# A change to a kernel

A Trainium2 kernel in raw Bass. Each change is traced through the code before it is run; then its result is given, and at the end why.

## The inputs

From the reference program:

~~~python
D_MODEL = 1024
BATCH = 1
SEQ = 1024
DEPTH = 2
RET_HEADS = 4
RET_DK = 128
RET_DV = 256
RET_CHUNK = 128
RET_QK_W = RET_HEADS * RET_DK
RET_V_W = RET_HEADS * RET_DV
DN_HEADS = 8
DN_DK = 128
DN_DV = 128
DN_CHUNK = 64
DN_QK_W = DN_HEADS * DN_DK
DN_V_W = DN_HEADS * DN_DV
CONV_K = 4
CONV_W = 2 * DN_QK_W + DN_V_W
ROPE_BASE = 10000.0
EPS = 1e-6
SPLITS = (RET_QK_W, RET_QK_W, RET_V_W, RET_V_W,
          DN_QK_W, DN_QK_W, DN_V_W, DN_V_W, DN_HEADS, DN_HEADS,
          D_MODEL, D_MODEL)
IN_W = sum(SPLITS)
kernel_name = "hybrid_retention_gated_deltanet_parallel"
_drawn_inputs = setup_inputs
def setup_inputs(seed: int = 0) -> dict:
    key = jax.random.key(seed)
    ks = jax.random.split(key, 12)
    f32 = jnp.float32
    x = jax.random.normal(ks[0], (BATCH, SEQ, D_MODEL), f32)
    norm_gain = 1.0 + 0.02 * jax.random.normal(ks[1], (DEPTH, D_MODEL), f32)
    w_in = jax.random.normal(ks[2], (DEPTH, D_MODEL, IN_W), f32) * D_MODEL ** -0.5
    conv_w = jax.random.normal(ks[3], (DEPTH, CONV_K, CONV_W), f32) * CONV_K ** -0.5
    a_log = jnp.log(jax.random.uniform(ks[4], (DEPTH, DN_HEADS), f32, 1.0, 16.0))
    dt = jnp.exp(jax.random.uniform(ks[5], (DEPTH, DN_HEADS), f32, np.log(1e-3), np.log(1e-1)))
    dt_bias = dt + jnp.log(-jnp.expm1(-dt))
    dn_norm_gain = 1.0 + 0.02 * jax.random.normal(ks[6], (DEPTH, DN_DV), f32)
    w_up_ret = jax.random.normal(ks[7], (DEPTH, RET_V_W, D_MODEL), f32) * RET_V_W ** -0.5
    w_up_dn = jax.random.normal(ks[8], (DEPTH, DN_V_W, D_MODEL), f32) * DN_V_W ** -0.5
    w_out = jax.random.normal(ks[9], (DEPTH, D_MODEL, D_MODEL), f32) * D_MODEL ** -0.5
    final_gain = 1.0 + 0.02 * jax.random.normal(ks[10], (D_MODEL,), f32)
    return {"x": x, "norm_gain": norm_gain, "w_in": w_in, "conv_w": conv_w, "a_log": a_log,
            "dt_bias": dt_bias, "dn_norm_gain": dn_norm_gain, "w_up_ret": w_up_ret,
            "w_up_dn": w_up_dn, "w_out": w_out, "final_gain": final_gain}
def setup_inputs(seed=0):
    import zlib
    import numpy as np
    out = dict(_drawn_inputs(seed))
    spreads = {}
    factors = {'dn_norm_gain': 6.295, 'final_gain': 2.92}
    for name, (base, spread) in spreads.items():
        noise = np.random.default_rng([zlib.crc32(name.encode()), seed]).standard_normal(out[name].shape)
        drawn = base * np.exp(spread * noise) if base else spread * noise
        out[name] = __import__('jax').numpy.asarray(drawn.astype(out[name].dtype))
    for name, factor in factors.items():
        out[name] = (out[name] * factor).astype(out[name].dtype)
    return out
~~~

## The kernel

This version passes the check below. Parts that the changes do not touch are left out, as marked.

~~~python
from contextlib import ExitStack
import numpy as np
import concourse.bass as bass
from concourse import mybir
F32 = mybir.dt.float32
F32R = mybir.dt.float32r
ALU = mybir.AluOpType
ACT = mybir.ActivationFunctionType
P = 128
D_MODEL, SEQ, DEPTH = 1024, 1024, 2
KT = D_MODEL // P
HALF = 512
NHALF = SEQ // HALF
CPH = HALF // P
NCH = SEQ // P
RH, RDV = 4, 256
# ... lines 17 to 24 left out
BASE = 16
NB = P // BASE
LEVELS = [16, 32, 64]
NLV = len(LEVELS)
LVW = P // 2
STAGES = 6
LOW_POOL, LOW_VECTOR = (0, 2, 4, 6), (1, 3, 5, 7)
LVC = LVW + 2
LV0 = P - BASE
# ... lines 34 to 44 left out
C_ID, C_ONE, C_UP, C_NT, C_NL, C_BD, C_LV = 0, P, 2 * P, 3 * P, 4 * P, 5 * P, 6 * P
C_E = C_LV + (NLV - 1) * LVW
C_ALL = C_E + BASE
ROW_CONV, ROW_NG, ROW_DN = 0, 96, 104
ROWS = 105
ARENA = 29984
O_ALL_AT = 13312
HIGH_AT = O_ALL_AT + KT * SEQ
# ... lines 53 to 56 left out
        self.sem, self.per = handle, per
    def after(self, t, k):
        return t * self.per + (self.per + k)
def constants():
    i = np.arange(P)
    row, col = i[:, None], i[None, :]
    parts = [row == col, row <= col, np.where(col >= row, 0.0, -1e30), np.where(row > col, 0.0, -1e30),
# ... lines 64 to 70 stand in the diff
    inv = np.power(np.float32(10000.0), -np.arange(half, dtype=np.float32) / np.float32(half)).astype(np.float32)
    ang = (np.arange(SEQ, dtype=np.float32)[:, None] * inv[None, :]).astype(np.float32).T
    cos, sin = np.cos(ang), np.sin(ang)
    rope = np.stack([np.concatenate([cos, cos]), np.concatenate([-sin, sin])], 1).astype(np.float32)
    ret = np.zeros((RH, P, 2 * P + 2), np.float64)
    for h in range(RH):
        lg = np.log1p(-(2.0 ** (-5 - h)))
        ret[h, :, 0:P] = np.where(col >= row, np.exp(np.maximum(col - row, 0) * lg), 0) * DK ** -0.5
        ret[h, :, P:2 * P] = np.exp((col + 1.0) * lg)
        ret[h, :, 2 * P] = np.exp((P - 1 - i) * lg) * DK ** -0.5
        ret[h, :, 2 * P + 1] = np.exp(P * lg)
    return {"masks": masks, "rope": rope.reshape(P, 2 * SEQ), "ret": ret.astype(np.float32)}
UNIT_BLOCKS = {"first": "QVDR", "even": "KZQ", "odd": "VDR", "even_last": ("Z", "rk", "rq"), "odd_last": ("rv0", "rv1")}
def unit_schedule(kind):
# ... lines 85 to 87 left out
    def at(n, *step):
        slots[n].append(step)
# ... lines 90 to 99 left out
    def begin(n, d, between=()):
# ... lines 101 to 105 left out
        at(n + 2, "nl", d)
    if first:
# ... lines 108 to 116 left out
        at(10, "nl", 0)
# ... lines 118 to 124 left out
        at(18, "firsts", 0)
# ... lines 126 to 242 left out
def build(nc, x, norm_gain, w_in, conv_w, a_log, dt_bias, dn_gain, w_up_ret, w_up_dn, w_out, final_gain,
          masks, rope, ret, out):
    ctx = ExitStack()
    with ctx:
        def sb(name, shape, dt=F32):
            return ctx.enter_context(nc.sbuf_tensor(name, shape, dt))
        def signal(name, per):
            s = Signal(ctx.enter_context(nc.semaphore(name)), per)
            signals.append(s)
# ... lines 252 to 255 left out
        act_hi = sb("act_hi", [P, KT, SEQ], F32R)
        act_lo = sb("act_lo", [P, KT, SEQ], F32R)
# ... lines 258 to 260 left out
        mk = sb("mk", [P, C_ALL])
# ... lines 262 to 268 left out
        arena = sb("arena", [P, ARENA])
        ident, upper, ones = mk[:, C_ID:C_ID + P], mk[:, C_UP:C_UP + P], mk[:, C_ONE:C_ONE + P]
        def lower(ap, i):
            return ap.rearrange("p (g w s) -> p g w s", w=2, s=LEVELS[i])[:, :, 1, :]
        def bcast4(ap):
            return ap.unsqueeze(1).to_broadcast([P, CPH, P])
# ... lines 275 to 277 left out
        o_all = nc.alloc_sbuf_tensor_at("o_all", [P, KT, SEQ], F32, offset=arena_at + 4 * O_ALL_AT)
        def ar(name, shape, dt=F32):
            n = int(np.prod(shape[1:]))
# ... lines 281 to 283 left out
            if dt is F32:
                v = arena[:, a:a + n]
# ... lines 286 to 292 left out
        raw = ar("raw", [P, 2, SEQ + 4])
# ... lines 294 to 296 left out
        kqv = ar("kqv", [P, 3, SEQ])
        gate_t = ar("gate_t", [P, 2, HALF])
        sq = ar("sq", [P, HALF])
        sz = ar("sz", [P, SEQ])
# ... lines 301 to 304 left out
        dect, xx, gd = (ar(n, [P, CPH, P]) for n in ("dect", "xx", "gd"))
        decl = [ar(f"decl{i}", [P, CPH, P]) for i in range(2)]
        nl = decl
        on = gd
        kc, kd, vb, aT, qd, xT = ([ar(n, [P, CPH, P]) for _ in range(2)] for n in ("kc", "kd", "vb", "aT", "qd", "xT"))
        lb = ar("lb", [P, CPH, BASE * BASE])
        vv = ar("vv", [P, CPH, LVW])
        xs, xm = vv[:, 0, :].rearrange("p (c i) -> p c i", c=CPH), vv[:, 1, :].rearrange("p (c i) -> p c i", c=CPH)
# ... lines 313 to 320 left out
        plan(HIGH_AT)
        rope_t = ar("rope_t", [P, 2, SEQ])
        swap_at = place["at"]
        swap = ar("swap", [P, 2, HALF])
        rkq = ar("rkq", [P, 2, SEQ])
        xc = arena[:, place["at"] + SEQ:place["at"] + SEQ + CPH * LVW + 2]
        rvt_hi = ar("rvt_hi", [P, NCH, RDV], F32R)
# ... lines 328 to 333 stand in the diff
        rcon = ar("rcon", [P, 2 * P + 2])
        def parts(name, at):
            plan(at)
            hi = ar(f"{name}_hi", [P, CPH, P], F32R)
            lo_at = place["at"]
            whole = ar(name, [P, CPH, P])
            plan(lo_at)
            return whole, hi, ar(f"{name}_lo", [P, CPH, P], F32R)
        rqd, rqd_hi, rqd_lo = parts("rqd", rt_at)
        rsc, rsc_hi, rsc_lo = parts("rsc", swap_at)
        plan()
        rth = ar("rth", [P, 2, HALF])
        rsz = ar("rsz", [P, 2, SEQ])
        ron_at = place["at"]
        ron = ar("ron", [P, CPH, RDV])
        rkd, rkd_hi, rkd_lo = parts("rkd", ron_at)
# ... lines 350 to 361 left out
        o_hi = ar("o_hi", [P, KT, SEQ], F32R)
# ... lines 363 to 368 left out
        o_lo = ar("o_lo", [P, KT, SEQ], F32R)
        plan()
        ssq0, diag0 = (ar(n, [P, HALF]) for n in ("ssq0", "diag0"))
        plan(2 * SEQ)
        w_raw2 = ar("w_raw2", [P, KT, P])
        fg_row = ar("fg_row", [P, D_MODEL])
        plan(5 * SEQ + 8)
# ... lines 376 to 378 left out
        assert place["at"] <= KT * SEQ, place
        plan(KT * SEQ + 4 * HALF)
        hfull = ar("hfull", [P, HBUF, HALF])
        prow = arena[0:ROWS, place["at"]:place["at"] + P]
# ... lines 383 to 392 left out
        ba = arena[0:32, place["at"]:place["at"] + SEQ]
        place["at"] += SEQ
        btk = ar("btk", [P, NCH, 16])
        sp = ar("sp", [P, 4, NCH * DH])
        rows8 = arena[0:DH, place["at"]:place["at"] + SEQ]
        place["at"] += SEQ
        dense_ps = ctx.enter_context(nc.psum_tensor("dense_ps", [P, 2, HALF], F32))
        wk = [ctx.enter_context(nc.psum_tensor(f"work{n}", [P, HALF], F32)) for n in range(6)]
        w_from = (w_raw, w_raw2)
        out_banks = [[wk[n][:, :], wk[n + 1][:, :]] for n in (0, 2, 4, 0, 2, 4, 0)]
        out_banks.append([dense_ps[:, 1, :], dense_ps[:, 0, :]])
# ... lines 404 to 431 left out
        zeros_ok = signal("halo_and_level_zeros", 2)
# ... lines 433 to 463 left out
        nl_ok, sv_s = signal("neg_l_ready", 1), signal("solve_steps", 2 * BASE - 2)
        l_st, l_in = signal("l_blocks_stored", 16 * NB), signal("l_blocks_loaded", 32)
        xs_ok = signal("solve_start_ready", 1)
        x_ok = signal("x_ready", NLV)
# ... lines 468 to 525 left out
        def _(eng):
# ... lines 527 to 550 left out
            def bias_vectors(at):
                eng.dma_start(abias[:, 0, :], dt_bias[at].unsqueeze(0).to_broadcast([P, DH])).then_inc(b_in.sem, 16)
                eng.dma_start(abias[:, 1, :], a_log[at].unsqueeze(0).to_broadcast([P, DH])).then_inc(b_in.sem, 16)
# ... lines 554 to 559 left out
            eng.dma_start(mk[:, C_UP:C_ALL], masks[:, P:C_ALL - P]).then_inc(const2_in, 16)
# ... lines 561 to 565 left out
            for l in range(DEPTH):
# ... lines 567 to 583 left out
                def l_store(u, half):
                    t = (l * (2 * DH) + u)
                    eng.wait_ge(nl_ok.sem, nl_ok.after(t, 1))
                    eng.wait_ge(l_in.sem, l_in.after(t, 0))
                    for a in range(NB if u else NB // 2):
                        seg = slice(BASE * a, BASE * (a + 1))
                        eng.dma_start(l_dram[a].rearrange("c i k -> i c k"), nl[half][seg, :, seg]).then_inc(l_st.sem, 16)
# ... lines 591 to 649 left out
                for i in range(NHALF * KT):
# ... lines 651 to 656 left out
                    elif i == 4:
                        eng.dma_start(fg_row, final_gain.unsqueeze(0).to_broadcast([P, D_MODEL])).then_inc(x0_stored, 16)
# ... lines 659 to 692 left out
        def _(eng):
            for s in signals[0::5]:
                eng.sem_inc(s.sem, s.per)
            def turn(bank, blocks):
                for c, src in enumerate(blocks):
                    mm = eng.transpose(wk[bank][:, c * P:(c + 1) * P], src, ident)
                return mm
            def dense_pieces(g, slot, hi, lo, inc=1, ready=None, halves=range(NHALF), bank=None, order=None):
                for b in halves:
                    seg = slice(b * HALF, (b + 1) * HALF)
                    to = b if bank is None else bank
                    for k in range(KT):
                        if k == 0:
                            if b == halves[0]:
                                eng.wait_ge(w_lo_ok.sem, w_lo_ok.after(g, 1))
                            eng.wait_ge(dense_free[to].sem, dense_free[to].after(g if order is None else order, 0))
# ... lines 709 to 715 left out
                        mm = eng.matmul(dense_ps[:, to, :], w_lo[:, slot, k, :], hi[:, k, seg],
                                        start=False, stop=(k == KT - 1))
                        if k == KT - 1:
                            mm.then_inc(dense_ok[to].sem, inc)
# ... lines 720 to 723 left out
            def v_pieces(g, h):
                hi, lo = v_weights(h)
                eng.wait_ge(w_lo_ok.sem, w_lo_ok.after(g + 1, 1))
                for i in range(NCH // 2):
                    eng.wait_ge(dense_free[i % 2].sem, dense_free[i % 2].after(g + i // 2, 0))
                    for a in range(2):
                        tok = slice((2 * i + a) * P, (2 * i + a + 1) * P)
                        dst = dense_ps[:, i % 2, a * RDV:(a + 1) * RDV]
                        for k in range(KT):
                            eng.matmul(dst, act_hi[:, k, tok], hi[:, k, :], start=(k == 0), stop=False)
                            eng.matmul(dst, act_lo[:, k, tok], hi[:, k, :], start=False, stop=False)
                            mm = eng.matmul(dst, act_hi[:, k, tok], lo[:, k, :], start=False, stop=(k == KT - 1))
                            if a == 1 and k == KT - 1:
                                mm.then_inc(dense_ok[i % 2].sem, 1)
                            if k % 2:
                                yield
            def gate_pieces(g, b, bank, order, ready):
# ... lines 741 to 743 left out
                for k in range(KT):
# ... lines 745 to 748 left out
                    mm = eng.matmul(dense_ps[0:16, bank, :], w_hi[:, BLK_BA % 2, k, 0:16], act_lo[:, k, seg],
                                    start=False, stop=(k == KT - 1))
                    if k == KT - 1:
                        mm.then_inc(dense_ok[bank].sem, 2)
                    yield
            def norm_tokens(t, b):
                eng.wait_ge(n_add.sem, n_add.after(2 * (t - 1) + b, KT))
                for c in range(CPH):
                    mm = eng.matmul(wk[2][:, 4 * b + c:4 * b + c + 1], ssq[b][:, c * P:(c + 1) * P], ones[:, 0:1],
                                    start=True, stop=True)
                mm.then_inc(n_ps.sem, 1)
# ... lines 760 to 767 left out
            def turn_out(i):
                if i == 0:
                    eng.wait_ge(xn_ok.sem, xn_ok.after((DEPTH - 1) * (NHALF * KT) + KT - 1, 1))
                for a in range(2):
                    if i >= 3:
                        eng.wait_ge(out_ok, 2 * (i - 3) + a + 1)
                    for c in range(4):
                        mm = turn_chunk(i, a, c)
                    mm.then_inc(out_ps, 1)
            def turn_early(i):
                eng.wait_ge(xn_ok.sem, xn_ok.after(DEPTH * NHALF * KT - 3, 1))
                for a in range(2):
                    eng.wait_ge(out_ok, 2 * (i - 3) + a + 1)
                    for c in range(4 - 2 * a):
                        mm = turn_chunk(i, a, c)
                    mm.then_inc(out_ps, 1)
# ... lines 784 to 787 left out
            def turn_late(i):
                eng.wait_ge(xn_ok.sem, xn_ok.after(DEPTH * NHALF * KT - 1, 1 + i - CPH))
                for c in range(3 if i < NCH - 1 else 0, 4):
                    mm = turn_chunk(i, 1, c)
                mm.then_inc(out_ps, 1)
            def last_pieces():
                g = n + BLK_OUT + NHALF * KT - 1
                for part in range(2):
                    to = 1 - part
                    seg = slice(HALF + part * HALF // 2, HALF + (part + 1) * HALF // 2)
                    dst = dense_ps[:, to, 0:HALF // 2]
# ... lines 799 to 803 left out
                    for k in range(KT):
# ... lines 805 to 807 left out
                        mm = eng.matmul(dst, w_lo[:, w, k, :], act_hi[:, k, seg], start=False, stop=(k == KT - 1))
                        if k == KT - 1:
                            mm.then_inc(dense_ok[to].sem, 1)
# ... lines 811 to 827 left out
            for l in range(DEPTH):
# ... lines 829 to 864 left out
                for c in range(NCH):
                    mm = eng.matmul(wk[1][:, 16 * c:16 * c + 16], ba[:, c * P:(c + 1) * P], mk[0:32, C_E:C_E + 16],
                                    start=True, stop=True)
                mm.then_inc(b_tokps.sem, 1)
                for _ in keys1:
                    pass
                def delta_unit(kind, h):
# ... lines 872 to 890 left out
                    for step in unit_schedule(kind):
# ... lines 892 to 899 left out
                        elif what == "rows":
                            eng.wait_ge(b_act.sem, b_act.after(l, 7))
                            eng.wait_ge(b_dve.sem, b_dve.after(l, 8))
                            for c in range(NCH):
                                mm = eng.transpose(wk[c // 4][0:DH, (c % 4) * P:(c % 4 + 1) * P], small[:, 1, :, c], ident)
                            mm.then_inc(b_rowps.sem, 1)
                        elif what == "gram":
# ... lines 907 to 909 left out
                            eng.wait_ge(nl_ok.sem, nl_ok.after(tn, 1 if d and t is not None else 0))
                            bank = 0 if d and t is None else 3
                            for c in range(CPH):
                                k_c = kqv[:, 0, half * HALF + c * P:half * HALF + (c + 1) * P]
                                mm = eng.matmul(wk[bank][:, c * P:(c + 1) * P], k_c, k_c, start=True, stop=True)
                            mm.then_inc(gram_ps.sem, 1)
# ... lines 916 to 918 left out
                        elif what == "qt":
                            eng.wait_ge(kqv_ok.sem, kqv_ok.after(hn, 3 + nb))
                            if t is not None:
                                eng.wait_ge(ob_ok.sem, ob_ok.after(t, 0))
                            turn(1 + nb, [ch(1, c) for c in range(CPH)]).then_inc(qt_ps.sem, 1)
                        elif what == "kq":
                            eng.wait_ge(kqv_ok.sem, kqv_ok.after(hn, 3 + nb))
                            eng.wait_ge(sq_ok.sem, sq_ok.after(tn, 1))
                            for c in range(CPH):
                                mm = eng.matmul(wk[1 + nb][:, c * P:(c + 1) * P], ch(0, c), ch(1, c), start=True, stop=True)
                            mm.then_inc(kq_ps.sem, 1)
                        elif what == "vt":
                            eng.wait_ge(kqv_ok.sem, kqv_ok.after(hn, 5 + nb))
                            if t is not None:
                                eng.wait_ge(st_ok.sem, st_ok.after(t, CPH))
                            else:
                                eng.wait_ge(nl_ok.sem, nl_ok.after(tn, 2))
                            turn(0, [ch(2, c) for c in range(CPH)]).then_inc(vt_ps.sem, 1)
                        elif what == "level_v":
# ... lines 938 to 951 stand in the diff
                                    mm = eng.matmul(wk[4][0:LVC, dst], weights, lower(xT[nb][:, c, :], i),
                                                    start=True, stop=True)
                            mm.then_inc(v_ps.sem, 1)
                        elif what == "level_x":
                            i = step[1]
                            eng.wait_ge(x_ok.sem, x_ok.after(tn, i + 1))
                            eng.wait_ge(vv_ok.sem, vv_ok.after(tn, i + 1))
# ... lines 959 to 965 stand in the diff
                                    mm = eng.matmul(wk[5][0:LVC, dst], xx[0:LV0, c, 0:LVC], vv[0:LV0, c, :], start=True, stop=True)
                            mm.then_inc(xp_ps.sem, 1)
                        elif what == "ks":
                            c = step[1]
                            if b == 0 and c == 0:
                                continue
                            if c == 0:
# ... lines 973 to 977 left out
                        elif what == "xu":
# ... lines 979 to 985 left out
                            eng.matmul(wk[0][:, P:2 * P], xT[b][:, c, :], u, start=True, stop=True).then_inc(xu_ps.sem, 1)
                        elif what == "so":
# ... lines 988 to 995 left out
                            dst = wk[1 + b][:, c * P:(c + 1) * P]
# ... lines 997 to 999 left out
                            if final:
                                eng.matmul(dst, qd[b][:, c, :], state[:, c % 2, :], start=True, stop=False)\
                                   .then_inc(st_ps.sem, 1)
                            elif not first:
                                eng.matmul(dst, qd[b][:, c, :], state[:, c % 2, :], start=True, stop=False)
                            eng.matmul(dst, aT[b][:, c, :], vn[:, c % 2, :], start=first, stop=True).then_inc(o_ps.sem, 1)
# ... lines 1006 to 1023 left out
                def ret_head(h, last):
# ... lines 1025 to 1030 left out
                    def three(to, a, b, start, stop):
                        eng.matmul(to, a[0], b[0], start=start, stop=False)
                        eng.matmul(to, a[0], b[1], start=False, stop=False)
                        return eng.matmul(to, a[1], b[0], start=False, stop=stop)
                    for hf in range(NHALF):
# ... lines 1036 to 1047 left out
                        for c in range(CPH):
                            mm = eng.matmul(wk[1][:, c * P:(c + 1) * P], ch(rkq[:, 0, :], c), ch(rkq[:, 1, :], c),
                                            start=True, stop=True)
                        mm.then_inc(rsc_ps.sem, 1)
# ... lines 1052 to 1054 left out
                        for c in range(CPH):
# ... lines 1056 to 1061 left out
                            dst = wk[4 if c < 2 else 1][:, (c % 2) * RDV:(c % 2 + 1) * RDV]
                            if c == 0:
                                eng.wait_ge(rlo_ok.sem, rlo_ok.after(t, RET_PARTS[f"s{hf}"]))
                            mm = three(dst, (rsc_hi[:, c, :], rsc_lo[:, c, :]), (rvt_hi[:, cc, :], rvt_lo[:, cc, :]),
                                       True, cc == 0)
                            if cc:
                                eng.wait_ge(rlo_ok.sem, rlo_ok.after(t, RET_PARTS[f"state{cc}"]))
                                mm = three(dst, (rqd_hi[:, c, :], rqd_lo[:, c, :]),
                                           (rstate_hi[:, cc % 2, :], rstate_lo[:, cc % 2, :]), False, True)
                            mm.then_inc(ro_ps.sem, 1)
# ... lines 1072 to 1125 left out
            for part, k in last_pieces():
# ... lines 1127 to 1132 left out
                if part and k == 4:
                    for c in range(4):
                        mm = turn_chunk(7, 0, c)
                    mm.then_inc(out_ps, 1)
# ... lines 1137 to 1140 left out
        def _(eng):
# ... lines 1142 to 1152 left out
            def norm_hi(t, b, k):
                eng.wait_ge(n_full.sem, n_full.after(2 * t + b, k + 1))
                eng.activation(act_hi[:, k, b * HALF:(b + 1) * HALF], hfull[:, k % HBUF, :], ACT.Copy).then_inc(n_hi.sem, 1)
# ... lines 1156 to 1184 left out
            for l in range(DEPTH):
# ... lines 1186 to 1194 left out
                def split_hi(g, slot):
# ... lines 1196 to 1198 left out
                    eng.activation(w_hi[:, slot, :, :], w_raw[:, :, :], ACT.Copy).then_inc(w_hi_ok.sem, 1)
# ... lines 1200 to 1229 left out
                def ret_swap(t, g, j, b):
                    eng.wait_ge(dense_ok[b].sem, dense_ok[b].after(g, 1))
                    eng.wait_ge(rrot.sem, rrot.after(t, 4 * j + 2 * b - 2))
                    for s in range(2):
                        eng.activation(swap[64 * s:64 * s + 64, b, :], dense_ps[64 - 64 * s:128 - 64 * s, b, :],
                                       ACT.Copy).then_inc(swap_ok.sem, 1)
# ... lines 1236 to 1241 left out
                def ret_hi(t, of, hi, whole):
                    eng.wait_ge(rop_ok.sem, rop_ok.after(t, RET_OPERANDS[of]))
                    eng.activation(hi[:, :, :], whole, ACT.Copy).then_inc(rhi_ok.sem, 1)
                raw_evac(n + 2, l * DH, 1)
                def delta_unit(kind, h):
# ... lines 1247 to 1256 left out
                    for step in unit_schedule(kind):
                        what = step[0]
                        if what == "gc":
# ... lines 1260 to 1262 left out
                            eng.activation(small[:, 1, :, :], wk[4][:, 0:64].rearrange("p (c h) -> p h c", h=DH), ACT.Copy)\
# ... lines 1264 to 1268 left out
                            eng.activation(small[:, 4, :, :], small[:, 1, :, :], ACT.Copy, scale=-1.0).then_inc(b_act.sem, 1)
                        elif what == "rows":
                            eng.wait_ge(b_rowps.sem, b_rowps.after(l, 1))
                            eng.activation(rows8[:, HALF:SEQ], wk[1][0:DH, :], ACT.Copy).then_inc(b_rows.sem, 1)
                        elif what == "evac":
                            blk, of, half = step[1:]
                            gg = g + (g0 + blk)
                            if of in "KQV":
                                raw_evac(gg, hc, 2 * "KQV".index(of) + half)
                            elif of == "Z":
# ... lines 1279 to 1283 left out
                            elif of in "DR":
                                a = "DR".index(of)
# ... lines 1286 to 1299 left out
                            elif of in ("rk", "rq"):
                                ret_swap(l * RH, gg, ("rk", "rq").index(of), half)
                            else:
                                ret_v(l * RH, gg, int(of[2]), half)
# ... lines 1304 to 1308 left out
                        elif what == "dec":
# ... lines 1310 to 1312 left out
                            for c in range(CPH):
                                ins = eng.activation(decl[wb][:, c, :], decl[wb][:, c, :], ACT.Exp,
                                                     bias=hs[:, 1, CPH * wb + c:CPH * wb + c + 1])
                            ins.then_inc(dec_ok.sem, 1)
                            eng.wait_ge(m_ok.sem, m_ok.after(w, 2))
                            for c in range(CPH):
                                ins = eng.activation(dect[:, c, :], dect[:, c, :], ACT.Exp,
                                                     bias=hs[:, 4, CPH * wb + c:CPH * wb + c + 1])
                            ins.then_inc(dec_ok.sem, 1)
# ... lines 1322 to 1325 left out
                            if t is not None:
                                eng.wait_ge(st_ok.sem, st_ok.after(t, CPH))
                            eng.activation(egl[:, wb, :], egcb[:, :, P - 1], ACT.Copy).then_inc(egl_ok.sem, 1)
                        elif what == "nl" and kind == "first" and step[1] == 0:
                            eng.wait_ge(nl_ok.sem, nl_ok.after(tn, 1))
                            eng.wait_ge(l_in.sem, l_in.after(tn, 0))
                            for a in range(NB // 2, NB):
                                seg = slice(BASE * a, BASE * (a + 1))
                                eng.dma_start(l_dram[a].rearrange("c i k -> i c k"), nl[0][seg, :, seg]).then_inc(l_st.sem, 16)
                        elif what == "firsts":
# ... lines 1336 to 1341 stand in the diff
                        elif what == "start":
                            eng.wait_ge(xp_ps.sem, xp_ps.after(tn, 0))
                            eng.activation(xs, mk[:, C_E:C_E + BASE].unsqueeze(1).to_broadcast([P, CPH, BASE]), ACT.Copy)\
                               .then_inc(xs_ok.sem, 1)
                        elif what == "kc":
                            eng.wait_ge(kqv_ok.sem, kqv_ok.after(hn, 1 + nb))
                            if t is not None:
                                eng.wait_ge(ks_ps[nb].sem, ks_ps[nb].after(hz, 0 if nb else CPH - 1))
                            eng.activation(kc[nb], kqv[:, 0, nb * HALF:(nb + 1) * HALF].rearrange("p (c t) -> p c t", c=CPH),
                                           ACT.Copy).then_inc(kc_ok.sem, 1)
                        elif what == "kq" and kind == "first":
# ... lines 1353 to 1355 left out
                            eng.dma_start(gcb, row_dram[0:1, HALF:SEQ].to_broadcast([P, HALF])).then_inc(row_in.sem, 16)
                        elif what == "qt":
                            eng.wait_ge(qt_ps.sem, qt_ps.after(tn, 1))
                            if t is not None:
                                eng.wait_ge(og_s.sem, og_s.after(t, 0))
                            eng.activation(sq, wk[1 + nb][:, :], ACT.Square).then_inc(sq_ok.sem, 1)
                        elif what == "xu":
# ... lines 1363 to 1365 left out
                            eng.activation(vn[:, c % 2, :], wk[0][:, P:2 * P], ACT.Copy).then_inc(vn_ok.sem, 1)
# ... lines 1367 to 1390 left out
                def o_d_hi(i):
# ... lines 1392 to 1395 left out
                    eng.activation(act_hi[:, k, b * HALF:(b + 1) * HALF], stage[:, s, :], ACT.Copy)\
# ... lines 1397 to 1452 left out
                for i in range(KT, 2 * KT):
# ... lines 1454 to 1458 left out
                    if i == KT + 3:
                        eng.wait_ge(rsz_ok.sem, rsz_ok.after(l * RH + RH - 1, 4))
                        eng.activation(o_hi[:, 0, :], o_all[:, 0, :], ACT.Copy).then_inc(oh_ok.sem, 1)
                eng.wait_ge(rob_ok.sem, rob_ok.after(l * RH + RH - 1, 4))
                for k in range(1, KT):
                    eng.activation(o_hi[:, k, :], o_all[:, k, :], ACT.Copy).then_inc(oh_ok.sem, 1)
# ... lines 1465 to 1504 left out
        def _(eng):
            for s in signals[1::5] + signals[2::5]:
                eng.sem_inc(s.sem, s.per)
            def split_w(g, slot, held=True, second=None):
# ... lines 1509 to 1515 left out
                eng.tensor_copy(w_hi[:, slot, :, :], w_from[second is not None][:, :, :]).then_inc(w_hi_ok.sem, 1)
# ... lines 1517 to 1643 left out
            for l in range(DEPTH):
                n = l * NBLK
                more = l + 1 < DEPTH
                eng.memset(raw[:, :, 0:3], 0.0).then_inc(zeros_ok.sem, 1)
# ... lines 1648 to 1681 left out
                eng.wait_ge(zeros_ok.sem, zeros_ok.after(l, 1))
# ... lines 1683 to 1726 left out
                def ret_low(t, of, lo, whole, hi):
                    eng.wait_ge(rhi_ok.sem, rhi_ok.after(t, RET_PARTS[of]))
# ... lines 1729 to 1739 left out
                def od_low(k):
                    eng.wait_ge(od_hi.sem, od_hi.after(l, KT + k + 1))
                    eng.tensor_tensor(act_lo[:, k, HALF:SEQ], stage[:, (KT + k) % STAGES, :],
                                      act_hi[:, k, HALF:SEQ].bitcast(F32), ALU.subtract).then_inc(od_lo_v.sem, 1)
# ... lines 1744 to 1751 left out
                def delta_unit(kind, h):
# ... lines 1753 to 1764 left out
                    for step in unit_schedule(kind):
# ... lines 1766 to 1792 left out
                        elif what == "mask" and kind == "first":
                            w = tn + step[1]
                            eng.wait_ge(row_in.sem, row_in.after(w, 16))
                            eng.tensor_tensor(decl[(nb + step[1]) % 2], bcast4(mk[:, C_NL:C_NL + P]), chunk_rows,
                                              ALU.subtract).then_inc(m_ok.sem, 1)
                            if step[1] == 0:
                                eng.tensor_tensor(dect, chunk_rows, bcast4(mk[:, C_NT:C_NT + P]), ALU.add)\
                                   .then_inc(m_ok.sem, 1)
                        elif what == "mask_t":
# ... lines 1802 to 1804 left out
                            eng.tensor_tensor(dect, chunk_rows, bcast4(mk[:, C_NT:C_NT + P]), ALU.add)\
# ... lines 1806 to 1828 left out
                        elif what == "diag":
                            tw = (tn + step[1])
                            eng.wait_ge(gram_ps.sem, gram_ps.after(tw, 1))
                            eng.tensor_tensor(gd, chunks(0 if step[1] and t is None else 3), bcast4(ident), ALU.mult)\
# ... lines 1833 to 1849 left out
                        elif what == "nl":
                            tw = (tn + step[1])
                            own, bank = nl[(nb + step[1]) % 2], 0 if step[1] and t is None else 3
                            eng.wait_ge(ky_s.sem, ky_s.after(tw, 6))
                            eng.wait_ge(dec_ok.sem, dec_ok.after(tw, 1))
                            for c in range(CPH):
                                ins = eng.scalar_tensor_tensor(out=own[:, c, :], in0=wk[bank][:, c * P:(c + 1) * P],
                                                               scalar=ky[:, 3, c:c + 1], in1=own[:, c, :],
# ... lines 1858 to 1863 stand in the diff
                            eng.tensor_tensor(kd[nb], chunks(4), per_token(hs[:, 3, ns_of]), ALU.mult).then_inc(kd_ok.sem, 1)
                        elif what == "vs":
                            eng.wait_ge(ky_p.sem, ky_p.after(tn, 1))
# ... lines 1867 to 1876 stand in the diff
                            eng.wait_ge(qe_s.sem, qe_s.after(tn, 1))
                            eng.tensor_scalar(qe[:, nb, :], qss, 4.0 * EPS * DK, 16.0 * EPS * EPS * DK, ALU.mult, ALU.add)\
                               .then_inc(qe_s.sem, 1)
                        elif what == ("kq_decay" if kind == "first" else "kq"):
                            eng.wait_ge(kq_ps.sem, kq_ps.after(tn, 1))
                            eng.wait_ge(dec_ok.sem, dec_ok.after(tn, 2))
                            if t is not None:
                                eng.wait_ge(o_ps.sem, o_ps.after(t, 0))
                            eng.tensor_tensor(aT[nb], chunks(1 + nb), dect, ALU.mult).then_inc(aT_ok.sem, 1)
                        elif what == "vt":
                            eng.wait_ge(vt_ps.sem, vt_ps.after(tn, 1))
                            eng.wait_ge(vs_ok.sem, vs_ok.after(tn, 1))
                            eng.tensor_tensor(vb[nb], chunks(0), per_token(ky[:, 5, :]), ALU.mult).then_inc(vb_ok.sem, 1)
                        elif what == "turn":
                            i = step[1]
# ... lines 1892 to 1899 stand in the diff
                                eng.transpose(xx[0:32, :, 0:32], xT[nb][0:32, :, 0:32])
                                eng.transpose(xx[32:64, :, 32:64], xT[nb][32:64, :, 32:64])
                            else:
                                eng.transpose(xx[32:64, :, 0:32], xT[nb][0:32, :, 32:64]).then_inc(x_ok.sem, 1)
                        elif what == "level_v":
# ... lines 1905 to 1912 stand in the diff
                                eng.tensor_copy(vv[0:LVW], wk[4][0:LVW, 0:CPH * LVW].rearrange("p (c t) -> p c t", c=CPH))\
                                   .then_inc(vv_ok.sem, 1)
                        elif what == "level_x":
                            i = step[1]
                            eng.wait_ge(xp_ps.sem, xp_ps.after(tn, i + 1))
                            new = wk[5][:, 0:CPH * LVW].rearrange("p (c t) -> p c t", c=CPH)
                            if i == 0:
                                part = lower(xT[nb].rearrange("p c t -> p (c t)"), i)[0:LV0]
                                eng.tensor_tensor(part, part, wk[5][0:LV0, 0:CPH * LVW].rearrange("p (g s) -> p g s", s=LEVELS[i]),
                                                  ALU.add).then_inc(xt_ok.sem, 1)
                            elif i == 1:
                                eng.tensor_copy(xT[nb][0:32, :, 32:64], new[0:32, :, 0:32])
                                eng.tensor_copy(xT[nb][64:96, :, 96:128], new[32:64, :, 32:64]).then_inc(xt_ok.sem, 1)
                            else:
                                eng.tensor_copy(xT[nb][0:LVW, :, LVW:P], new[0:LVW]).then_inc(xt_ok.sem, 1)
                        elif what == "solve":
                            k = step[1]
                            left = BASE - 1 - k
# ... lines 1931 to 1935 left out
                            column = lb.rearrange("p c (i k) -> p c i k", i=BASE)[:, :, k + 1:BASE, k]
                            eng.tensor_tensor(xm[:, :, 0:left], column, xs[:, :, k:k + 1].to_broadcast([P, CPH, left]),
                                              ALU.mult).then_inc(sv_s.sem, 1)
                            eng.wait_ge(sv_s.sem, sv_s.after(tn, 2 * k + 1))
                            eng.tensor_tensor(xs[:, :, k + 1:BASE], xs[:, :, k + 1:BASE], xm[:, :, 0:left], ALU.add)\
                               .then_inc(sv_s.sem, 1)
                        elif what == "spread":
                            eng.wait_ge(sv_s.sem, sv_s.after(tn, 2 * BASE - 2))
                            if t is not None:
                                eng.wait_ge(xu_ps.sem, xu_ps.after(t, 0))
                            eng.tensor_tensor(xT[nb].rearrange("p c (a i) -> p c a i", i=BASE),
                                              xs.unsqueeze(2).to_broadcast([P, CPH, NB, BASE]),
                                              mk[:, C_BD:C_BD + P].rearrange("p (a i) -> p a i", i=BASE).unsqueeze(1)
                                              .to_broadcast([P, CPH, NB, BASE]), ALU.mult).then_inc(xt_ok.sem, 1)
# ... lines 1950 to 1997 left out
                def ret_head(h, last):
# ... lines 1999 to 2007 left out
                    for hf in range(NHALF):
# ... lines 2009 to 2065 left out
                        for c in range(CPH):
                            o_src = wk[4 if c < 2 else 1][:, (c % 2) * RDV:(c % 2 + 1) * RDV]
                            ins = eng.tensor_scalar(ron[:, c, :], o_src, bmv[:, c, 0:1], brs[:, 1, c:c + 1],
                                                    ALU.subtract, ALU.mult)
                        ins.then_inc(ron_ok.sem, 1)
# ... lines 2071 to 2145 left out
                for i in range(NHALF * KT):
# ... lines 2147 to 2165 left out
                    if not more and i == NHALF * KT - 1:
                        for c in range(CPH):
# ... lines 2168 to 2172 left out
                            quarter = slice(c % 2 * P, (c % 2 + 1) * P)
# ... lines 2174 to 2211 left out
        def _(eng):
# ... lines 2213 to 2253 left out
            for l in range(DEPTH):
# ... lines 2255 to 2257 left out
                def delta_unit(kind, h):
# ... lines 2259 to 2268 left out
                    for step in unit_schedule(kind):
# ... lines 2270 to 2276 left out
                        elif what == "mask" and kind != "first":
# ... lines 2278 to 2280 left out
                            eng.tensor_tensor(decl[(nb + step[1]) % 2], bcast4(mk[:, C_NL:C_NL + P]), gcb3, ALU.subtract).then_inc(m_ok.sem, 1)
                            eng.wait_ge(aT_ok.sem, aT_ok.after(w, 0))
                            eng.tensor_tensor(dect, gcb3, bcast4(mk[:, C_NT:C_NT + P]), ALU.add).then_inc(m_ok.sem, 1)
# ... lines 2284 to 2332 left out
                for k in LOW_POOL:
                    eng.wait_ge(od_hi.sem, od_hi.after(l, KT + k + 1))
                    eng.tensor_tensor(act_lo[:, k, HALF:SEQ], stage[:, (KT + k) % STAGES, :],
                                      act_hi[:, k, HALF:SEQ].bitcast(F32), ALU.subtract).then_inc(od_lo_p.sem, 1)
# ... lines 2337 to 2370 left out
def kernel(**inputs):
# ... lines 2372 to 2377 left out
    for name, a in given.items():
        arrays[f"in_{name}"] = a
        args.append(nc.dram_tensor(f"in_{name}", a.shape, mybir.dt.from_np(a.dtype), kind="ExternalInput").ap())
# ... lines 2381 to 2384 left out
~~~

## The check

Each version is built for the chip and then run in the instruction-level simulator with its race detector on. The run must end, and the outputs must be finite and agree with the reference within bounds. A version can fail by a data race, a semaphore race, a deadlock, NaN or inf, wrong values, a read of memory that it has not written, or a refusal by the build. The simulator fills memory that was never written with NaN and refuses most reads of bytes that still belong to an earlier tile. The race detector takes semaphore waits and drains, with what follows from them, as order. Queue order serves between TensorE's matmuls and transposes, except in the row-tile case below; on another engine it does not order a compute instruction's write after an earlier compute instruction's read, whatever the distance. It also counts as data races, when nothing orders them, two engines on one PSUM bank and 32-partition quadrant, reads included; two matmuls from different row tiles of one tiling mode into one bank and quadrant; and two Pool instructions in which different Q7 cores both read or both write the same 16 partitions, the cores being counted from each operand's start partition. A wait on an engine's compute instruction covers its earlier compute instructions. Most reads of SBUF or PSUM bytes last written under another tensor's name are refused, padding included.

## Change 1, to the kernel above

~~~diff
--- before.py
+++ after.py
@@ -64,7 +64,10 @@
              row // BASE == col // BASE]
     for s in LEVELS[:-1]:
         level = (row // (2 * s) == col // (2 * s)) & (row % (2 * s) < s) & (col % (2 * s) >= s)
-        parts.append(level.reshape(P, P // (2 * s), 2, s)[:, :, 1, :].reshape(P, LVW))
+        level = level.reshape(P, P // (2 * s), 2, s)[:, :, 1, :].reshape(P, LVW)
+        if s == BASE:
+            level = np.concatenate([level.reshape(P // (2 * s), 2, s, LVW)[:, 0].reshape(LVW, LVW), 0 * level[LVW:]])
+        parts.append(level)
     parts.append(row % BASE == col[:, 0:BASE])
     masks = np.concatenate([np.asarray(p, np.float32) for p in parts], 1)
     half = DK // 2
@@ -328,6 +331,8 @@
         xc4 = xc[:, 0:CPH * LVW].rearrange("p (c t) -> p c t", c=CPH)
         xc_end = place["at"] - SEQ + CPH * LVW + 2
         nlf = arena[:, xc_end:xc_end + CPH * LVW + 2]
+        nlb = arena[:, xc_end - SEQ - CPH * LVW - 2:xc_end - SEQ]
+        xb = arena[:, xc_end - SEQ:xc_end - SEQ + CPH * P].rearrange("p (c t) -> p c t", c=CPH)
         rt_at = place["at"]
         rt1 = ar("rt1", [P, HALF])
         rt2 = ar("rt2", [P, HALF])
@@ -938,14 +943,12 @@
                             i = step[1]
                             eng.wait_ge(xt_ok.sem, xt_ok.after(tn, i + 1))
                             if i == 0:
-                                eng.wait_ge(nl_ok.sem, nl_ok.after(tn, 1))
                                 eng.wait_ge(kd_ok.sem, kd_ok.after(tn, 1))
-                            if i == 1:
                                 eng.wait_ge(nlf_ok.sem, nlf_ok.after(tn, 1))
                             for c in range(CPH):
                                 dst = slice(c * LVW, (c + 1) * LVW)
                                 if i == 0:
-                                    mm = eng.matmul(wk[4][0:LV0, dst], nl[nb][:, c, 0:LV0], lower(xT[nb][:, c, :], i),
+                                    mm = eng.matmul(wk[4][0:LVC, dst], nlb[:, c * LVW:c * LVW + LVC], lower(xT[nb][:, c, :], i),
                                                     start=True, stop=True)
                                 else:
                                     weights = nlf[:, c * LVW:c * LVW + LVC] if i == 1 else nl[nb][:, c, 0:LVC]
@@ -959,7 +962,7 @@
                             for c in range(CPH):
                                 dst = slice(c * LVW, (c + 1) * LVW)
                                 if i == 0:
-                                    mm = eng.matmul(wk[5][0:LV0, dst], xx[0:LV0, c, 0:LV0], vv[0:LV0, c, :], start=True, stop=True)
+                                    mm = eng.matmul(wk[5][0:LV0, dst], xb[0:LV0, c, 0:LV0], vv[0:LV0, c, :], start=True, stop=True)
                                 elif i == 1:
                                     mm = eng.matmul(wk[5][0:LVC, dst], xc[0:LV0, c * LVW:c * LVW + LVC], vv[0:LV0, c, :], start=True, stop=True)
                                 else:
@@ -1336,6 +1339,8 @@
                             w, of = tn + step[1], nl[(nb + step[1]) % 2]
                             eng.wait_ge(nl_ok.sem, nl_ok.after(w, 1))
                             eng.wait_ge(v_ps.sem, v_ps.after(w - 1, 2) if step[1] else v_ps.after(tn, 0))
+                            eng.activation(nlb[:, 0:CPH * LVW].rearrange("p (g s) -> p g s", s=BASE),
+                                           of.rearrange("p c (g w s) -> p (c g) w s", w=2, s=BASE)[:, :, 0, :], ACT.Copy)
                             eng.activation(nlf[:, 0:CPH * LVW].rearrange("p (c w s) -> p c w s", c=CPH, w=2),
                                            of.rearrange("p c (w u s) -> p c w u s", w=2, u=2)[:, :, :, 0, :], ACT.Copy)\
                                .then_inc(nlf_ok.sem, 1)
@@ -1858,6 +1863,13 @@
                                                                op0=ALU.mult, op1=ALU.mult)
                             ins.then_inc(nl_ok.sem, 1)
                         elif what == "kt":
+                            if t is None:
+                                eng.memset(nlb[:, CPH * LVW:CPH * LVW + 2], 0.0)
+                                eng.memset(nlf[:, CPH * LVW:CPH * LVW + 2], 0.0)
+                                for zeros in (xb, xx, vv[LVW:P, 2:CPH, :]):
+                                    eng.memset(zeros, 0.0)
+                                eng.memset(xc, 0.0).then_inc(zeros_ok.sem, 1)
+                                eng.wait_ge(zeros_ok.sem, zeros_ok.after(l, 2))
                             eng.wait_ge(kt_ps.sem, kt_ps.after(tn, 1))
                             if t is not None:
                                 eng.wait_ge(st_ps.sem, st_ps.after(t, 0))
@@ -1867,10 +1879,6 @@
                             eng.scalar_tensor_tensor(out=ky[:, 5, :], in0=ky[:, 4, :], scalar=0.5, in1=hs[:, 0, ns_of],
                                                      op0=ALU.mult, op1=ALU.mult).then_inc(vs_ok.sem, 1)
                         elif what == "qe":
-                            if t is None:
-                                eng.memset(nlf[:, CPH * LVW:CPH * LVW + 2], 0.0)
-                                eng.memset(xc, 0.0).then_inc(zeros_ok.sem, 1)
-                                eng.wait_ge(zeros_ok.sem, zeros_ok.after(l, 2))
                             eng.wait_ge(sq_ok.sem, sq_ok.after(tn, 1))
                             eng.tensor_reduce(qss, sq.rearrange("p (c t) -> p c t", c=CPH), mybir.AxisListType.X, ALU.add)\
                                .then_inc(qe_s.sem, 1)
@@ -1892,8 +1900,11 @@
                             eng.wait_ge(xt_ok.sem, xt_ok.after(tn, i + 1))
                             eng.wait_ge(xp_ps.sem, xp_ps.after(tn, i))
                             if i == 0:
-                                eng.transpose(xx.rearrange("p c t -> p (c t)"), xT[nb].rearrange("p c t -> p (c t)"))\
-                                   .then_inc(x_ok.sem, 1)
+                                for quarter in range(P // 32):
+                                    to = 32 * (quarter // 2)
+                                    firsts = xT[nb].rearrange("p c (g r) -> p c g r", r=32)[32 * quarter:32 * quarter + 32, :, 2 * (quarter // 2):2 * (quarter // 2) + 2, 0:BASE]
+                                    ins = eng.transpose(xb[to:to + 32, :, 32 * quarter:32 * quarter + 32].rearrange("p c (a s) -> p c a s", s=BASE), firsts)
+                                ins.then_inc(x_ok.sem, 1)
                             elif i == 1:
                                 eng.transpose(xc4[0:32, :, 0:32], xT[nb][0:32, :, 0:32])
                                 eng.transpose(xc4[32:64, :, 32:64], xT[nb][64:96, :, 64:96]).then_inc(x_ok.sem, 1)
@@ -1905,8 +1916,8 @@
                             i = step[1]
                             eng.wait_ge(v_ps.sem, v_ps.after(tn, i + 1))
                             if i == 0:
-                                level = mk[0:LV0, C_LV + i * LVW:C_LV + (i + 1) * LVW].unsqueeze(1).to_broadcast([LV0, CPH, LVW])
-                                eng.tensor_tensor(vv[0:LV0], wk[4][0:LV0, 0:CPH * LVW].rearrange("p (c t) -> p c t", c=CPH), level,
+                                level = mk[0:LVW, C_LV + i * LVW:C_LV + (i + 1) * LVW].unsqueeze(1).to_broadcast([LVW, CPH, LVW])
+                                eng.tensor_tensor(vv[0:LVW], wk[4][0:LVW, 0:CPH * LVW].rearrange("p (c t) -> p c t", c=CPH), level,
                                                   ALU.mult).then_inc(vv_ok.sem, 1)
                             else:
                                 eng.wait_ge(xp_ps.sem, xp_ps.after(tn, i))
~~~

### Trace

1. The hunks in order.
- `constants`: the `s == BASE` level mask is compacted to 64 rows and padded with zero rows. The shape stays [128, 64].
- New arena views `nlb` (258 columns) and `xb` ([P, 4, 128]).
- TensorE `level_v`, i == 0: the `nl_ok` wait goes and the `nlf_ok` wait moves from i == 1. The weights are `nlb`, the output is `wk[4][0:LVC]`.
- TensorE `level_x`, i == 0: the weights are `xb` instead of `xx`.
- ScalarE `firsts`: a new copy into `nlb`, with no increment of its own.
- VectorE `kt`: memsets of the `nlb` and `nlf` tails, `xb`, `xx`, `vv[LVW:P, 2:CPH, :]` and `xc`; `zeros_ok`.
- VectorE `qe`: the old memsets and the `zeros_ok` wait are removed.
- VectorE `turn`, i == 0: four transposes into `xb`.
- VectorE `level_v`, i == 0: writes `vv[0:LVW]` instead of `vv[0:LV0]`.

2. Layout. Let B be the start of `rvt_hi`, 2048 columns long (8 × 256). `xc` is B+1024 to B+1282. The left-out line 328 is taken to allocate `rvt_lo`, also 2048 long, which gives `xc_end` = B+4096−1024+258 = B+3330. Then `nlf` is B+3330 to B+3588, `nlb` is B+2048 to B+2306 and `xb` is B+2306 to B+2818. The four views are disjoint and lie in `rvt_lo` or `rvt_hi` bytes. The arena does not grow.

3. Does `nlb` get written before its read? The copy takes `of` as [p, 16, 16]: the first 16 columns of each 32-column group, 64 per chunk, 256 in all. Chunk c reads `nlb[:, 64c:64c+66]`. For c = 0 that is 0:66. For c = 3 it is 192:258, whose last two columns come from the `kt` memset under the name `arena`. The copy precedes the `nlf` copy, which increments `nlf_ok`. A wait on an engine's compute instruction covers its earlier compute instructions, so `nlf_ok.after(tn, 1)` at i == 0 orders it. `firsts` itself waits `nl_ok.after(w, 1)`, which carries the removed `nl_ok` wait for level 2's read of `nl[nb]`.

4. Can `firsts` overwrite `nlb` while TensorE still reads it? It waits `v_ps.after(w - 1, 2)` or `v_ps.after(tn, 0)`. Both come after level 0's matmuls of the previous unit. With `step[1]` set, w−1 is tn and its levels 0 and 1 are complete. One `nlb` buffer is therefore enough. Can the earlier `nlf_ok` wait form a cycle? `at(18, "firsts", 0)` needs only `nl_ok` and the previous unit's `v_ps`. The slot of `level_v` 0 is left out, so ScalarE's order against it cannot be traced.

5. Values at level 0, V step. Output row m = 16g+s is `nl` column 32g+s, for m < 64. The new mask row 16g+s is the old mask row 32g+s, and the old mask was non-zero only where `row % 32 < 16`. So `vv[0:64]` holds exactly the old non-zero rows, compacted. Rows 64 and 65 of `wk[4]` are not read.

6. Values at level 0, X step. `level_x` needs `xb[16g+s, c, t] = xT[t, 32g+s]` wherever t is a first-half row of group g. Quarter q reads partitions 32q:32q+32 and groups 2(q//2) and 2(q//2)+1, columns 0:16, which is 128 elements per partition. It writes partitions `to:to+32`, columns 32q:32q+32.
- q = 0: `xb[16a+s, t] = xT[t, 32a+s]`. This is the diagonal block for a = 0, t < 16, and zero elsewhere by the `C_BD` mask.
- q = 1: t in 32:64, non-zero for a = 1, t in 32:48, rows 16:32.
- q = 2: `to` = 32, groups 2 and 3, rows 32:48 against t in 64:80.
- q = 3: rows 48:64 against t in 96:112.

The unwritten blocks, rows 0:32 × columns 64:128 and rows 32:64 × columns 0:64, are zero from the memset and nothing else writes them. Second-half rows t receive zero, as they did under the old mask. The four writes are disjoint, and each is a 32-partition, 32×32 transpose. A partition-shifted 32-row transpose is the form already used at `xc4[32:64] ← xT[64:96]`. The Trainium skill does not say whether a strided four-dimensional input is accepted. The reuse of `xb` is held by `xp_ps.after(tn, 0)` in `turn`.

7. Rows 64:112 of the contraction. `xb[64:112]` is zero, but `vv[64:112]` is read and must be finite and written. Chunks 0 and 1 are `xs` and `xm`. `xs` is fully written by `start`. `xm[:, :, 0:left]` is written with left at most 15, so column 15 of each 16-wide piece is never written by `solve`. These are `vv[:, 1, 15]`, `vv[:, 1, 31]`, `vv[:, 1, 47]` and `vv[:, 1, 63]`.

Before the change, `vv[0:LV0]` was written whole at level 0, which covered rows 64:112. Now only `vv[0:LVW]` is written, and the memset covers `2:CPH` only. So `vv[64:112, 1, 15+16j]` has no printed writer in the delta phase, yet `vv[0:LV0, c, :]` reads it for c = 1 in the first unit.

The first solve step is k = 0, left = 15. The `solve_steps` count of 2·16−2 = 30 gives 15 steps, k = 0 to 14, which confirms it.

8. What do those bytes hold? `vv` is a slice of `arena`. Its offset is the sum of the allocations before it. The printed ones add up to: `raw` 2056, `kqv` 3072, `gate_t` 1024, `sq` 512, `sz` 1024, `dect`/`xx`/`gd` 1536, `decl` 1024, twelve tiles 6144 and `lb` 1024, for 17416. Unprinted tiles add to that. This exceeds `O_ALL_AT` = 13312, so a `plan` call in the left-out lines must move part of the list.

If an earlier `arena` view overlaps this space, it may have left finite values there. If so, zero weights cancel them in layer 0. In layer 1 the bytes may be last written under `o_hi`, `o_lo` or `o_all`, and the check refuses such a read. If never written, the read is refused or 0 × NaN spoils `wk[5]`. The offsets that decide this are left out.

9. `xx` at level 2. It is read as `xx[0:112, c, 0:66]`. The turn writes [0:32, 0:32], [32:64, 32:64] and [32:64, 0:32]. The block [0:32, 32:64] and rows 64:112 formerly came from the full transpose. The memset now zeroes them once per layer, and no printed line dirties them.

10. Order of the memsets. VectorE waits `zeros_ok.after(l, 2)` on its own last memset, and `zeros_ok` still gets 2 increments per layer. TensorE's `kd_ok.after(tn, 1)` follows that wait, so all later reads are covered. Against ScalarE, `firsts` writes `nlb[0:256]` and `start` writes `vv[:, 0, :]`, both disjoint from the zeroed bytes. The `vv` slice starts at partition 64, which is legal. What orders the memsets after the previous layer's readers of those bytes is left out.

11. Weighing. Semaphore counts, masks and transposes close. The one printed fault is step 7: `vv[64:112, 1, 15+16j]` lost its only writer and is read by `level_x` at i == 0 on every schedule. It survives only if an earlier `arena`-named write left finite data there in both layers. A race from the earlier memsets and a refused transpose shape are only possible. The forecast is a refused read of unwritten or foreign bytes, with NaN second.

Verdict before the run: it reads memory that it has not written, or goes out of bounds (chance of passing: 40 in 100).

### Result

The version read memory that it had not written, or went out of bounds.

~~~text
RuntimeError: Attempt to read data for sbuf tensor arena (id: 18) accessed memory that's potentially conflicting with
  - o_all_49 (line 281, 
~~~

## Trying a fix

Step 7 found it: the `arena` read that likely met `o_all_49` bytes is `vv[0:LV0, c, :]` at c = 1, with column 15 of each `xm` piece unwritten. The message is cut at `line 281`. The repair zeroes only those columns, leaving those that `solve` uses alone.

~~~diff
--- before.py
+++ after.py
@@ -1867,5 +1867,5 @@
                                 eng.memset(nlb[:, CPH * LVW:CPH * LVW + 2], 0.0)
                                 eng.memset(nlf[:, CPH * LVW:CPH * LVW + 2], 0.0)
-                                for zeros in (xb, xx, vv[LVW:P, 2:CPH, :]):
+                                for zeros in (xb, xx, vv[LVW:P, 2:CPH, :], xm[LVW:P, :, BASE - 1:BASE]):
                                     eng.memset(zeros, 0.0)
                                 eng.memset(xc, 0.0).then_inc(zeros_ok.sem, 1)
~~~

Rows 64:112 of `vv` are then all written under `arena` in each layer: `xs` by `start`, fifteen columns per piece by `solve`, the rest by memsets that `kd_ok` orders before `level_x`. No count or space changes, and the new bytes are disjoint from everything `solve` reads. The remaining risk is a second fault that the refusal hid: the place of `kt` against `turn` 0, or a race with the earlier layer's users. A pass is likelier. Chance of passing: 73 in 100.

The patched version passed the check.

The pass confirms that the unwritten columns of chunk 1 were the fault; the patched version was not run on a chip. The patch cures it: the columns are defined once per layer, and the change is kept whole. It adds one VectorE memset under the existing `zeros_ok` wait. The message is cut, so it does not show which of those columns the refused read met first, nor in which layer; nor does the pass prove any hunk alone. No other printed place had to change for the check.

## Why change 1 failed

The check refuses a plain matmul's read of bytes last written under another tensor's name, even against a zero weight. In the kernel before the change, level 0 wrote `vv[0:LV0]` whole, so every row read had a writer under `arena`.

The matching rows `xb[64:112]` are zero, so on a chip finite fp32 leftovers would add nothing; a NaN would survive the zero weight (not run).

The trace in hindsight. Step 7 decided it. Two steps are false in part. Step 2 takes line 328 for a left-out `rvt_lo` allocation, but that line stands in the diff as `xc4 = ...`. So `xc_end` is B+2048−1024+258 = B+1282, the end of `xc`; `nlf` is B+1282 to B+1540, `nlb` is B to B+258 and `xb` is B+258 to B+770. The four views are still disjoint, all inside `rvt_hi`. Step 8's sum of 17416 recounts, but its "must" does not follow: `o_all` is laid over the arena from 13312, so the list can run into it without any `plan` call. Steps 4, 8 and 10 stopped at left-out lines. The message answers step 8's question of the foreign name: `o_all`. The run ended in the refusal, and no NaN was reported. The patched version keeps the strided transposes, the earlier `nlf_ok` wait and the moved memsets, so the doubts of steps 4, 6 and 10 close for the build and simulator only.

To carry over. When a change narrows a write but keeps the wider read, list the writer of every byte still read, even where a zero weight would cancel it. For aliased scratch such as `xm`, use the written range of its loop (`0:left`), not the shape of the view.
